# A change to a kernel

A Trainium2 kernel in raw Bass for eight cores. Each change is traced through the code before it is run; then its result is given, and at the end why.

## The inputs

From the reference program:

~~~python
D_MODEL = 1024
BATCH = 4
SEQ = 4096
DEPTH = 1
HEAD_DIM = 64
HEADS_PER_GROUP = D_MODEL // 128
ATT_GROUPS = ((128, 1), (512, 4), (2048, 16))
N_ATT_GROUPS = len(ATT_GROUPS)
N_ATT_HEADS = N_ATT_GROUPS * HEADS_PER_GROUP
ATT_WIDTH = N_ATT_HEADS * HEAD_DIM
ATT_OUT_WIDTH = HEADS_PER_GROUP * HEAD_DIM
ROT_DIM = HEAD_DIM // 4
ROPE_THETA = 500000.0
Q_BLOCK = 128
POOL_WINDOWS = (2, 4, 8, 16)
POOL_GROUPS = len(POOL_WINDOWS)
POOL_GROUP_WIDTH = D_MODEL // 8
POOL_WIDTH = POOL_GROUPS * POOL_GROUP_WIDTH
IN_WIDTH = 3 * ATT_WIDTH + POOL_WIDTH + 2 * D_MODEL
D_FF = -(-8 * D_MODEL // (3 * 256)) * 256
NORM_EPS = 1e-6
kernel_name = "hybrid_dilated_attn_pool_gated_block"
def setup_inputs(seed: int = 0) -> dict:
    key = jax.random.key(seed)
    ks = jax.random.split(key, 16)
    f32 = jnp.float32
    def dense(k, shape, fan_in):
        return jax.random.normal(k, shape, f32) * (fan_in ** -0.5)
    def gain(k, shape):
        return jnp.ones(shape, f32) + 0.02 * jax.random.normal(k, shape, f32)
    return {
        "x": jax.random.normal(ks[0], (BATCH, SEQ, D_MODEL), f32),
        "norm_mix": gain(ks[1], (DEPTH, D_MODEL)),
        "w_in": dense(ks[2], (DEPTH, D_MODEL, IN_WIDTH), D_MODEL),
        "w_pool_group": dense(ks[3], (DEPTH, POOL_GROUPS, POOL_GROUP_WIDTH, POOL_GROUP_WIDTH), POOL_GROUP_WIDTH),
        "pool_scale": gain(ks[4], (DEPTH, POOL_WIDTH)),
        "w_att_branch": dense(ks[5], (DEPTH, ATT_OUT_WIDTH, D_MODEL), ATT_OUT_WIDTH),
        "w_pool_branch": dense(ks[6], (DEPTH, POOL_WIDTH, D_MODEL), POOL_WIDTH),
        "w_out": dense(ks[7], (DEPTH, D_MODEL, D_MODEL), D_MODEL),
        "norm_ffn": gain(ks[8], (DEPTH, D_MODEL)),
        "w_ffn_gate": dense(ks[9], (DEPTH, D_MODEL, D_FF), D_MODEL),
        "w_ffn_up": dense(ks[10], (DEPTH, D_MODEL, D_FF), D_MODEL),
        "w_ffn_down": dense(ks[11], (DEPTH, D_FF, D_MODEL), D_FF),
        "norm_final": gain(ks[12], (D_MODEL,)),
    }
~~~

## The kernel

This version passes the check below. Parts that the changes do not touch are left out, as marked.

~~~python
import numpy as np
import concourse.bass as bass
import concourse.mybir as mybir
from concourse.bass_utils import run_bass_kernel_spmd
from contextlib import ExitStack
F32 = mybir.dt.float32
BF16 = mybir.dt.bfloat16
ALU = mybir.AluOpType
AF = mybir.ActivationFunctionType
D = 1024
S = 4096
NT = 2048
DFF = 2816
NJ = 22
# ... lines 15 to 18 left out
UT_H, UT_O, ATT = 0, 8192, 16384
CST, MSK, ONE = 20480, 20608, 21120
A0 = 21248
QK_OFF = (A0, A0 + 3744, A0 + 7968)
V_OFF = (A0 + 2112, A0 + 6048, A0 + 11040)
ACC = A0 + 14112
WP = A0 + 18208
PT = A0 + 21280
RP, RPS, RT1, RT2 = A0 + 22816, A0 + 23584, A0 + 24352, A0 + 24736
# ... lines 28 to 34 stand in the diff
WO = (A0 + 3072, A0 + 24352, A0 + 28192, A0 + 28704, A0 + 29216, A0 + 30912, A0 + 31424, MSK)
ACTT, RS2 = 8192, 19456
FT, SQ2 = ACC, A0
WGU = (RING, A0 + 3744, A0 + 5792)
WD = (A0 + 7840, A0 + 28192)
SIL = A0 + 10656
OST = (A0 + 27168, A0 + 27680, A0 + 2048, A0 + 2560)
LQK = (4224, 4608, 6144)
TOFF = (0, 2112, 4416)
PIECES = ((1536, 512), (2048, 512), (2560, 512), (3072, 512), (3584, 512), (1024, 512), (512, 512), (0, 512))
class Tok:
    __slots__ = ("sem", "val")
    def __init__(self, sem, val):
        self.sem, self.val = sem, val
# ... lines 49 to 51 left out
class Prog:
    ENGS = ("pe", "act", "dve", "pool", "sp")
    CE = ("pe", "act", "dve", "pool")
    def __init__(self, nc, es):
        self.nc, self.es = nc, es
        self.ops = {e: [] for e in self.ENGS}
        self.esem = {e: es.enter_context(nc.semaphore("es_" + e)) for e in self.CE}
        self.ecnt = {e: 0 for e in self.CE}
# ... lines 60 to 62 left out
    def dsem(self):
        self.nsem += 1
        return DSem(self.es.enter_context(self.nc.semaphore(f"ds{self.nsem}")))
    def _waits(self, eng, after):
        waits = []
        for t in after:
# ... lines 69 to 74 left out
            waits.append((t.sem, t.val))
        return waits
    def op(self, eng, fn, after=()):
        waits = self._waits(eng, after)
        self.ecnt[eng] += 1
        self.ops[eng].append((waits, fn, (self.esem[eng], 1)))
        return Tok(self.esem[eng], self.ecnt[eng])
    def dma(self, q, out, in_, ds, after=()):
        waits = self._waits(q, after)
        ds.cnt += 16
        self.ops[q].append((waits, lambda e: e.dma_start(out=out, in_=in_), (ds.sem, 16)))
        t = Tok(ds.sem, ds.cnt)
        self.dma_out.append(t)
        return t
    def wait(self, eng, after):
        waits = self._waits(eng, after)
        if waits:
            self.ops[eng].append((waits, None, None))
    def barrier(self):
# ... lines 94 to 97 left out
        toks = [Tok(self.esem[e], self.ecnt[e]) for e in self.CE if self.ecnt[e] > 0] + list(best.values())
        self.dma_out = []
        for e in self.ENGS:
            self.wait(e, toks)
    def emit(self):
        with self.nc.Block() as block:
            for e, deco in (("pe", block.tensor), ("act", block.scalar), ("dve", block.vector),
                            ("pool", block.gpsimd), ("sp", block.sync)):
                ops = self.ops[e]
                def body(eng, ops=ops):
                    for waits, fn, inc in ops:
                        for s, v in waits:
                            eng.wait_ge(s, v)
                        if fn is not None:
                            ins = fn(eng)
                            if inc is not None:
                                ins.then_inc(inc[0], inc[1])
                deco(body)
# ... lines 116 to 132 left out
def build_program():
    nc = bass.Bass("TRN2", target_bir_lowering=False)
    dr = lambda n, s, k="ExternalInput": nc.dram_tensor(n, list(s), F32, kind=k).ap()
    T = dict(
        x=dr("x", [128, 8 * 4096]), w_in=dr("w_in", [128, 8 * 7168]), tab=dr("tab", [128, 7488]), cst=dr("cst", [128, 128]),
        msk=dr("msk", [128, 1024]), wpg=dr("wpg", [128, 512]), wab=dr("wab", [128, 4 * D]), wpb=dr("wpb", [128, 4 * D]),
        wout=dr("wout", [128, 8 * D]), wgu=dr("wgu", [128, 16 * DFF]), wd=dr("wd", [128, 8 * DFF]),
        oT=dr("oT", [D, NT], "ExternalOutput"),
        rin=nc.dram_tensor("rin", [2, 32 * 6144], BF16, kind="Internal").ap(),
        rout=nc.dram_tensor("rout", [2, 32 * 6144], BF16, kind="Internal").ap())
    with ExitStack() as es:
        P = Prog(nc, es)
# ... lines 145 to 147 left out
def _body(nc, es, P, T):
    x, w_in, tab, cst, msk, wpg, wab, wpb, wout, wgu, wd, oT, rin, rout = [
        T[k] for k in ("x", "w_in", "tab", "cst", "msk", "wpg", "wab", "wpb", "wout", "wgu", "wd", "oT", "rin", "rout")]
    nview = [0]
    def at(name, off, n, dt):
        return nc.alloc_sbuf_tensor_at(name, [128, n], dt, offset=BASE + 4 * off)[:, :]
    ps_s = es.enter_context(nc.psum_tensor("ps_s", [128, 1024], F32))
    ps_o = es.enter_context(nc.psum_tensor("ps_o", [128, 1024], F32))
    ps_p = es.enter_context(nc.psum_tensor("ps_p", [128, 2048], F32))
    PSB = [ps_s[:, 0:512], ps_s[:, 512:1024], ps_o[:, 0:512], ps_o[:, 512:1024]] + \
          [ps_p[:, 512 * i:512 * i + 512] for i in range(4)]
    def f32(name, off, n):
        nview[0] += 1
        return at(f"{name}{nview[0]}", off, n, F32)
    def bf(name, off, n):
        nview[0] += 1
        return at(f"{name}{nview[0]}", off, n, BF16)
    def mm(out, lhsT, rhs, start, stop, after=()):
        return P.op("pe", lambda e: e.matmul(out, lhsT=lhsT, rhs=rhs, start=start, stop=stop), after)
    def mmx(out, lhsT, rhs, start, stop, after=()):
        return P.op("pe", lambda e: e.matmul(out, lhsT=lhsT, rhs=rhs, start=start, stop=stop,
                                             skip_group_check=True), after)
    def act(out, in_, func, after=(), **kw):
        return P.op("act", lambda e: e.activation(out=out, in_=in_, func=func, **kw), after)
    def tt(out, in0, in1, op, after=()):
        return P.op("dve", lambda e: e.tensor_tensor(out=out, in0=in0, in1=in1, op=op), after)
    def stt(out, in0, scalar, in1, op0, op1, after=()):
        return P.op("dve", lambda e: e.scalar_tensor_tensor(out=out, in0=in0, scalar=scalar, in1=in1,
                                                            op0=op0, op1=op1), after)
# ... lines 177 to 179 left out
    cstv = at("cst_s", CST, 128, F32)
    mskv = at("msk_s", MSK, 1024, BF16)
    onev = at("one_s", ONE, 128, BF16)
    tabv = at("tab_s", TABO, 7488, BF16)
    wpv = [at(f"wp{i}", o, 3072, BF16).rearrange("p (c n) -> p c n", c=8) for i, o in enumerate((WP, WP + 1536, WP2))]
    t_cst = P.dma("sp", cstv, cst, P.dsem())
    t_one = P.op("dve", lambda e: e.memset(onev, 1.0))
    def tile_of(w, o, c, n):
        return w[:, o:o + c * n].rearrange("p (c n) -> p c n", c=c)
    d_wp = [P.dsem() for _ in range(3)]
    d_tab = [P.dsem() for _ in range(3)]
    t_wp = [P.dma("pool", wpv[u], tile_of(w_in, 3072 * u, 8, 384), d_wp[u]) for u in range(2)]
    t_msk = P.dma("pool", mskv, msk, P.dsem())
    def load_tab(g, after):
        c = slice(TOFF[g], TOFF[g] + LQK[g] // 2)
        return P.dma("pool", tabv[:, c], tab[:, c], d_tab[g], after=after)
    bank_free = [None] * 4
    nbank = [0]
    def take_bank():
        k = nbank[0] % 4
        nbank[0] += 1
        return k, PSB[4 + k]
# ... lines 202 to 212 stand in the diff
    def squares(i):
# ... lines 214 to 221 stand in the diff
        k, ps = take_bank()
        t = None
        for c in range(8):
            t = mm(ps[:, 0:n], onev, u_of(i)[:, c, :], c == 0, c == 7, after=[ts[c], t_one, bank_free[k]])
        r = rsv[i % 2][:, 0:n]
        t_ln = act(r, ps[:, 0:n], AF.Ln, after=[t, t_cst, t_u[i - 2] if i > 1 else None], scale=1.0 / D,
                   bias=cstv[:, 96:97])
        bank_free[k] = t_ln
        t = act(r, r, AF.Exp, after=[t_ln], scale=-0.5)
        for c in range(8):
            t_uc[i][c] = t_u[i] = stt(u_of(i)[:, c, :], piece[i][:, c, :], cstv[:, c:c + 1], r, ALU.mult, ALU.mult,
                                      after=[t])
    qk = [at(f"qk{g}", QK_OFF[g], LQK[g], BF16) for g in range(3)]
    vs = [at(f"v{g}", V_OFF[g], NBLK[g] * 192, BF16).rearrange("p (b k) -> p b k", k=192) for g in range(3)]
    acc = [at(f"acc{e}", ACC + 2048 * e, 2048, F32) for e in range(2)]
# ... lines 237 to 245 stand in the diff
        t_ones[g] = P.op("dve", lambda e: e.memset(vs[g][:, :, 64:128], 1.0), after)
    slot_free = [None] * 3
    t_v = [None] * 12
    t_rope = [None] * 12
    def qk_item(u, wcol, src, col, n, dst, d, i_src=None):
        def emit():
            k, ps = take_bank()
            t = None
            for c in range(8):
                t = mm(ps[:, 0:n], wpv[u % 3][:, c, wcol:wcol + 128], src[:, c, col:col + n], c == 0, c == 7,
                       after=[t_wp[u], bank_free[k], t_uc[i_src][c] if i_src is not None else None])
            bank_free[k] = act(dst, by_residue(ps[:, 0:n], d), AF.Copy, after=[t, slot_free[u % 3]])
        return emit
    def v_item(u, batch, i_src=None):
        g = u % 3
        d = GROUPS[g][1]
        def emit():
            k, ps = take_bank()
            t = None
            for i, (b, src, s0) in enumerate(batch):
                for c in range(8):
                    t = mm(ps[:, i * 128:(i + 1) * 128], src[:, c, s0:s0 + 127 * d + 1:d], wpv[u % 3][:, c, 256:384],
                           c == 0, c == 7, after=[t_wp[u], bank_free[k], t_uc[i_src][c] if i_src is not None else None])
            nb, b0 = len(batch), batch[0][0]
            by = batch[1][0] - b0 if nb > 1 else 1
            outv = vs[g][:, b0:b0 + by * (nb - 1) + 1:by, :].rearrange("p b (h k) -> p b h k", k=64)[:, :, 0:3:2, :]
            inv = ps[:, 0:nb * 128].rearrange("p (b h k) -> p b h k", b=nb, h=2)
            if u < 2:
                t_v[u] = bank_free[k] = P.op("dve", lambda e: e.tensor_copy(out=outv, in_=inv), [t, slot_free[g]])
            else:
                t_v[u] = bank_free[k] = act(outv, inv, AF.Copy, after=[t, slot_free[g]])
        return emit
    d_r = [P.dsem() for _ in range(4)]
    rope_free = [None]
    def rope_gather(u):
# ... lines 281 to 285 left out
        t_q = Tok(P.esem["act"], P.ecnt["act"])
        for e in range(2):
            t = P.dma("sp", rows[16 * e:16 * e + 16, :], qk[g][64 * e:64 * e + 16, :], d_r[0], after=[t_q])
        t2 = P.dma("sp", rp[:, 0:n // 4], fine, d_r[1], after=[t, rope_free[0]])
        for e in range(2):
            for h in range(2):
                o, i = 64 * e + 32 * h, 64 * e + 32 - 32 * h
                t2 = P.dma("sp", rps[o:o + 32, 0:n // 4], fine[i:i + 32, :], d_r[1])
        return t2
    def rope_turn(u, t_in):
# ... lines 296 to 317 stand in the diff
        rope_free[0] = ts
    def v_blocks(g):
        d = GROUPS[g][1]
        blocks = []
        for b in range(16):
            r, qb = divmod(b, 16 // d)
            blocks.append((b, uto, r + 128 * d * qb))
        for r in range(d):
            blocks.append((16 + r, uth, 2048 - 128 * d + r))
# ... lines 327 to 331 left out
    def halo_item(u, m=0, i_src=None):
        g = u % 3
        d = GROUPS[g][1]
        h = 128 * d
        if g == 2:
            return qk_item(u, 128, uth, 512 * m, 512, own_dst(qk[g][:, 4096:6144], d, m), d, i_src)
        return qk_item(u, 128, uth, 2048 - h, h, by_residue_dst(qk[g][:, 4096:4096 + h], d), d, i_src)
# ... lines 339 to 353 left out
    pend = []
# ... lines 355 to 384 left out
    def weighted(item):
        u, s, i, t_m = item
        g = u % 3
        sp = u // 3
        m = s // 2
        tl = None
        for q, (b, pb) in enumerate(step_blocks(g, s)):
            for e in range(2):
                c = 256 * (s % 2) + 128 * q
                o = ps_o[:, 512 * e + c:512 * e + c + 128]
                p0 = 512 * e + 256 * q
                mmx(o, vs[g][:, pb, 64 * e:64 * e + 128], pts[i][:, p0:p0 + 128], s % 2 == 0 and q == 0, False,
                    after=[t_m, t_v[u], t_ones[g], o_free[e]])
                tl = mmx(o, vs[g][:, b, 64 * e:64 * e + 128], pts[i][:, p0 + 128:p0 + 256], False,
                         s % 2 == 1 and q == 1)
        pt_free[i] = tl
        if s == 7:
            slot_free[g] = tl
        if s % 2 == 0:
            return
        for e in range(2):
            po = ps_o[:, 512 * e:512 * e + 512]
            av = chunk_view(acc[e], g, m)
            if g == 0:
                acc_t[e] = o_free[e] = act(av, po, AF.Copy, after=[tl, att_done[m]])
            else:
                acc_t[e] = o_free[e] = tt(av, chunk_cont(po, g), av, ALU.add, after=[tl, acc_t[e]])
        if u % 3 == 2 and m == 3:
            for c in range(4):
                norm_q.append((sp, c))
    def finish(sp, c):
        j = c % 2
        nt = ntm[j]
        cols = slice(512 * c, 512 * c + 512)
        den = [acc[0][64:128, cols], acc[1][0:64, cols]]
        t = None
        for e in range(2):
            t = act(nt[64 * e:64 * e + 64, :], den[e], AF.Ln, after=[acc_t[0], acc_t[1], nt_free[j]])
        t = act(nt, nt, AF.Exp, after=[t], scale=-1.0)
        for e in range(2):
            pr = slice(64 * e, 64 * e + 64)
            att_done[c] = tt(att[pr, sp, cols], acc[e][pr, cols], nt[pr, :], ALU.mult, after=[t])
        nt_free[j] = att_done[c]
# ... lines 428 to 452 stand in the diff
            do_step()
        while pend and pend[0][0] <= u:
            weighted(pend.pop(0))
    def load_wp(u, after=None):
        t_wp.append(P.dma("pool", wpv[u % 3], tile_of(w_in, 3072 * u, 8, 384), d_wp[u % 3],
                          after=[Tok(P.esem["pe"], P.ecnt["pe"]), t_rope[u - 2], t_rope[u - 1]] if after is None else after))
    zw = [at(f"zw{gz}", WP + 512 * gz, 1024, BF16).rearrange("p (c n) -> p c n", c=8) for gz in range(4)]
    wpgv = at("wpgs", WP + 2048, 512, BF16)
    ones_of(0)
    ones_of(1)
    t_ld = [load_piece(i) for i in range(3)]
    b0, b1, b2 = v_blocks(0), v_blocks(1), v_blocks(2)
    sq = [squares(0)]
# ... lines 466 to 476 stand in the diff
        if k == 1:
# ... lines 478 to 484 stand in the diff
        m = i - 1
        todo = [own_item(0, 0, m, i), own_item(0, 1, m, i), own_item(1, 0, m, i), own_item(1, 1, m, i),
                v_item(0, b0[4 * m:4 * m + 4], i), v_item(1, b1[m:16:4], i)]
        for k, item in enumerate(todo):
            run(item, {1: 0, 3: 1}.get(k) if i == 4 else None)
            behind(k, i)
    slot_free[2] = t_u[5]
    ones_of(2, [t_u[5]])
    load_wp(3)
# ... lines 494 to 496 left out
    for k, item in enumerate(far):
# ... lines 498 to 503 left out
    for u in range(3, 12):
        retire(u - 3)
        items, nqk = unit_items(u)
        for k, item in enumerate(items):
            run(item, u if k == nqk - 1 else None)
        if u + 3 < 12:
            load_wp(u + 3)
        if u == 9:
            t_pe = Tok(P.esem["pe"], P.ecnt["pe"])
            t_zw = [P.dma("pool", zw[gz], tile_of(w_in, 36864 + 1024 * gz, 8, 128), P.dsem(), after=[t_pe])
                    for gz in range(3)]
        if u == 10:
            t_pe = Tok(P.esem["pe"], P.ecnt["pe"])
            t_zw.append(P.dma("pool", zw[3], tile_of(w_in, 36864 + 3072, 8, 128), P.dsem(), after=[t_pe]))
# ... lines 518 to 526 stand in the diff
    for gz in range(4):
        for c in range(8):
            t_halo = mm(psh[:, 16 * gz:16 * gz + 16], zw[gz][:, c, :], uth[:, c, 2032:2048], c == 0, c == 7,
                        after=[t_zw[gz], bank_free[kh]])
    halo_tok = [act(zbuf[gz][0][:, 0:16], psh[:, 16 * gz:16 * gz + 16], AF.Copy, after=[t_halo]) for gz in range(4)]
# ... lines 532 to 543 stand in the diff
            z, zn = zbuf[gz][kb], zbuf[gz][1 - kb]
            k, psz = take_bank()
            t = None
            for c in range(8):
                t = mm(psz[:], zw[gz][:, c, :], uto[:, c, cols], c == 0, c == 7, after=[bank_free[k]])
# ... lines 549 to 572 stand in the diff
        k, psp = take_bank()
        pre_free[gz] = mm(psp[:], wpgv[:, gz * 128:(gz + 1) * 128], pre[gz], True, True,
                          after=[t_p, t_wpg, bank_free[k]])
        t_pl[0] = bank_free[k] = act(poolt[gz][:, cols], psp[:], AF.Copy, after=[pre_free[gz], t_it, slot_free[0]],
                                     scale=cstv[:, 24 + gz:25 + gz])
    merged = bf("merged_", MERGED, 8 * 2048).rearrange("p (c t) -> p c t", c=8)
    ring = []
    for i in range(2):
        o = RING + 1536 * i
        ring.append((bf("ga_", o, 1024).rearrange("p (c n) -> p c n", c=8),
                     bf("gp_", o + 512, 1024).rearrange("p (c n) -> p c n", c=8),
                     bf("ab_", o + 1024, 512).rearrange("p (c n) -> p c n", c=4),
                     bf("pb_", o + 1280, 512).rearrange("p (c n) -> p c n", c=4)))
    sig = [[f32("sig_", SIG + (2 * i + k) * 512, 512) for k in range(2)] for i in range(2)]
    m12 = [[f32("m12_", M12 + (2 * i + k) * 512, 512) for k in range(2)] for i in range(2)]
    d_rg = [P.dsem(), P.dsem()]
    t_ring = [None] * 8
    def load_ring(dc, after):
        i = dc % 2
        ga, gp, ab, pb = ring[i]
        P.dma("pool", ga, tile_of(w_in, 40960 + 2048 * dc, 8, 128), d_rg[i], after=after)
# ... lines 594 to 606 stand in the diff
            pool_mm()
    while pend:
        weighted(pend.pop(0))
        if b1_pend:
            pool_mm()
    while b1_pend:
        pool_mm()
    while norm_q:
        finish(*norm_q.pop(0))
    def all_toks():
        return [Tok(P.esem[e], P.ecnt[e]) for e in P.CE]
    t_b1 = all_toks()
    P.wait("sp", t_b1)
# ... lines 620 to 629 stand in the diff
    t_mg = {}
    iters = [(dc, tg) for dc in range(8) for tg in range(4)]
    def gates(it):
        dc, tg = iters[it]
        s = it % 2
        ga, gp = ring[dc % 2][0:2]
        cols = slice(tg * 512, tg * 512 + 512)
        bA, bP = PSB[4 * s], PSB[4 * s + 1]
# ... lines 638 to 644 left out
    def branches(it):
        dc, tg = iters[it]
        s = it % 2
        ab, pb = ring[dc % 2][2:4]
        cols = slice(tg * 512, tg * 512 + 512)
# ... lines 650 to 655 left out
        t_m1 = tt(m12[s][0], bYA[:], sig[s][0], ALU.mult, after=[tYA, pfree[s][0], mfree[s]])
        t_m2 = tt(m12[s][1], bYP[:], sig[s][1], ALU.mult, after=[tYP, pfree[s][1]])
        pfree[s][2], pfree[s][3] = t_m1, t_m2
        sgfree[s] = t_m2
        t_mg[tg] = mfree[s] = tt(merged[:, dc, cols], m12[s][0], m12[s][1], ALU.add, after=[t_m1, t_m2])
    gates(0)
    for it in range(32):
        if it + 1 < 32:
            gates(it + 1)
# ... lines 665 to 670 stand in the diff
    ftv = bf("ftv_", FT, 8 * 1024).rearrange("p (c t) -> p c t", c=8)
    wguv = [bf("wguv_", o, 4096).rearrange("p (c n) -> p c n", c=8) for o in WGU]
    wdv = [bf("wdv_", o, 5632).rearrange("p (j n) -> p j n", j=NJ) for o in WD]
    sq2 = bf("sq2_", SQ2, 4096).rearrange("p (c t) -> p c t", c=8)
    sil = [f32("sil_", SIL + i * 512, 512) for i in range(2)]
    ost = [f32("ost_", o, 512) for o in OST]
    d_g = [P.dsem() for _ in range(3)]
    d_d = [P.dsem() for _ in range(2)]
    d_out = [P.dsem() for _ in range(4)]
    gfree = [[t_b2pe], [], []]
    dfree = [[], []]
    ostfree = [None] * 4
    out_toks = []
    C = dict(gi=0, di=0, oi=0, ofree2=[None] * 4)
    def norm_a(src_fn, after):
        return [act(sq2[:, c, :], src_fn(c), AF.Square, after=after) for c in range(8)]
    def norm_b(ts, psb, rsv, free=None):
        t = None
        for c in range(8):
            t = mm(psb[:], onev, sq2[:, c, :], c == 0, c == 7, after=[ts[c], t_one, free])
        t_ln = act(rsv, psb[:], AF.Ln, after=[t, t_cst], scale=1.0 / D, bias=cstv[:, 96:97])
        t_ex = act(rsv, rsv, AF.Exp, after=[t_ln], scale=-0.5)
        return t, t_ln, t_ex
    def make_c1(pp, first_after, ft_after):
        st = {}
        def src(tl_):
            tg = 2 * pp + tl_
            return lambda c: ht[c][:, tg * 512:tg * 512 + 512]
        def fin(tl_, t_ex):
            tg = 2 * pp + tl_
            for c in range(8):
                st["t_ft"] = stt(ftv[:, c, tl_ * 512:tl_ * 512 + 512], ht[c][:, tg * 512:tg * 512 + 512],
                                 cstv[:, 8 + c:9 + c], rs2[tl_], ALU.mult, ALU.mult, after=[t_ex] + list(ft_after))
        def s0():
            st["ts"] = norm_a(src(0), first_after() if callable(first_after) else first_after)
        def s1():
            t_mm, t_ln, t_ex = norm_b(st["ts"], PSB[0], rs2[0], C.get("free01"))
            fin(0, t_ex)
            st["ts"] = norm_a(src(1), [t_mm, Tok(P.esem["dve"], P.ecnt["dve"])])
        def s2():
# ... lines 711 to 744 stand in the diff
        for jb in range(11):
            if pp == 0 and jb == 0 and C.get("alt") is not None:
                wblk, t_w, i = C["alt"][0], C["alt"][1], None
            else:
                i = C["gi"] % 3
                C["gi"] += 1
                wblk = wguv[i]
                t_w = P.dma("pool", wblk, tile_of(wgu, 4096 * jb, 8, 512), d_g[i], after=gfree[i])
            for jj in range(2):
                j = 2 * jb + jj
                for tl_ in range(2):
                    lc = slice(tl_ * 512, tl_ * 512 + 512)
# ... lines 757 to 760 left out
                    for c in range(8):
                        tG = mm(bG[:], wblk[:, c, jj * 256:jj * 256 + 128], ftv[:, c, lc], c == 0, c == 7,
                                after=[t_w, t_ft, gufree[s][0]])
                    for c in range(8):
                        tU_ = mm(bU[:], wblk[:, c, jj * 256 + 128:jj * 256 + 256], ftv[:, c, lc], c == 0, c == 7,
                                 after=[gufree[s][1]])
                    t_s = act(sil[s], bG[:], AF.Silu, after=[tG, silfree[s]])
                    gufree[s][0] = t_s
# ... lines 769 to 787 stand in the diff
            C["di"] += 1
            t_w = P.dma("pool", wdv[i], tile_of(wd, 5632 * db, NJ, 256), d_d[i], after=dfree[i])
            for dd in range(2):
                dc = 2 * db + dd
                for tl_ in range(2):
                    tg = 2 * pp + tl_
                    cols = slice(tg * 512, tg * 512 + 512)
                    lc = slice(tl_ * 512, tl_ * 512 + 512)
                    b = it % 4
                    it += 1
                    t = None
                    for j in range(NJ):
# ... lines 800 to 817 stand in the diff
    steps, st0 = make_c1(0, all_toks, [])
    bfree = pfree[0][2:4] + pfree[1]
    it = 0
    for tg in range(4):
        cols = slice(tg * 512, tg * 512 + 512)
        for dc in range(8):
            b = it % 6
            it += 1
            t = None
            for c in range(8):
                t = mm(PSB[2 + b][:], wo[dc][:, c, :], merged[:, c, cols], c == 0, c == 7, after=[t_wo[dc], bfree[b], t_mg[tg]])
            bfree[b] = tt(ht[dc][:, cols], PSB[2 + b][:], ht[dc][:, cols], ALU.add, after=[t, t_h])
        if tg < 3:
# ... lines 831 to 862 stand in the diff
            best[id(t_.sem)] = t_
    P.wait("sp", list(best.values()))
_NC_CACHE = {}
def _host_consts(hf):
    f32 = np.float32
    inv_freq = 500000.0 ** (-(np.arange(0, 16, 2, dtype=np.float64)) / 16.0)
    pos = np.concatenate([np.arange(2048) + (hf - 1) * 2048, np.arange(2048) + hf * 2048]).astype(np.float64)
    ang = pos[None, :] * inv_freq[:, None]
    cs, sn = np.cos(ang).astype(f32), np.sin(ang).astype(f32)
    tab = np.zeros((128, 7488), f32)
    for g, (_, d) in enumerate(GROUPS):
# ... lines 874 to 876 left out
        cols = np.concatenate([own, own, halo])
        n = len(cols) // 4
        for p in range(128):
            row, quarter = (p // 4) % 16, p % 4
            at = cols[quarter * n:quarter * n + n]
# ... lines 882 to 889 left out
def make_in_maps(x, norm_mix, w_in, w_pool_group, pool_scale, w_att_branch, w_pool_branch,
# ... lines 891 to 894 left out
    cols = []
    for sp in range(4):
# ... lines 897 to 910 left out
    wd = tiled(np.asarray(w_ffn_down, f32)[0], np.arange(D), 256)
# ... lines 912 to 914 left out
    wout = tiled(np.asarray(w_out, f32)[0], np.arange(D), 128)
# ... lines 916 to 931 left out
        for gz in range(4):
# ... lines 933 to 952 left out
~~~

## The check

Each version is built for the chip and then run in the instruction-level simulator with its race detector on. The run must end, and the outputs must be finite and agree with the reference within bounds. A version can fail by a data race, a semaphore race, a deadlock, NaN or inf, wrong values, a read of memory that it has not written, or a refusal by the build. The simulator fills memory that was never written with NaN and refuses most reads of bytes that still belong to an earlier tile.

## Change 1, to the kernel above

~~~diff
--- before.py
+++ after.py
@@ -28,7 +28,6 @@
 TABO = A0 + 25120
 NTMP = A0 + 28864
 WP2 = A0 + 29888
-RTD = A0 + 31424
 POOLT = (A0, A0 + 1024, A0 + 2048, WP2)
 MERGED, HT4, HT5 = A0 + 3744, A0 + 11936, A0 + 18208
 SIG, M12, RING = ACC, ACC + 2048, TABO
@@ -202,11 +201,16 @@
     xbuf = [at("xs0", ATT, 4096, F32), at("xs1", ACC, 4096, F32), at("xs2", QK_OFF[2], 4096, F32)]
     rsv = [at(f"rs{j}", NTMP + 512 * j, 512, F32) for j in range(2)]
     d_x = [P.dsem() for _ in PIECES]
+    d_xh = [[P.dsem(), P.dsem()] for _ in range(2)]
     t_u = [None] * len(PIECES)
     t_uc = [[None] * 8 for _ in PIECES]
     piece = [xbuf[i % 3].rearrange("p (c t) -> p c t", c=8) for i in range(8)]
     def load_piece(i):
-        return P.dma("sp" if i < 5 else "pool", piece[i], tile_of(x, 4096 * i, 8, 512), d_x[i], after=[t_u[i - 3]] if i > 2 else [])
+        after = [t_u[i - 3]] if i > 2 else [t_wp[1]] if i else []
+        if i > 1:
+            return [P.dma("sp" if i < 5 else "pool", piece[i], tile_of(x, 4096 * i, 8, 512), d_x[i], after=after)] * 2
+        return [P.dma("sp", piece[i][:, 4 * h:4 * h + 4, :], tile_of(x, 4096 * i + 2048 * h, 4, 512), d_xh[i][h],
+                      after=after) for h in range(2)]
     def u_of(i):
         t0, n = PIECES[i]
         return uth[:, :, t0:t0 + n] if t0 < 2048 else uto[:, :, t0 - 2048:t0 - 2048 + n]
@@ -214,8 +218,8 @@
         ts = []
         for c in range(8):
             o, p = u_of(i)[:, c, :], piece[i][:, c, :]
-            ts.append(tt(o, p, p, ALU.mult, after=[t_ld[i]]) if i == 0 and c % 2 else
-                      act(o, p, AF.Square, after=[t_ld[i]]))
+            ts.append(tt(o, p, p, ALU.mult, after=[t_ld[i][c // 4]]) if i == 0 and c % 2 else
+                      act(o, p, AF.Square, after=[t_ld[i][c // 4]]))
         return ts
     def normalize(i, ts):
         n = PIECES[i][1]
@@ -237,9 +241,6 @@
     pts = [at(f"pt{i}", PT + 512 * i, 1024, BF16) for i in range(3)]
     rp, rps = at("rp", RP, 1536, BF16), at("rps", RPS, 1536, BF16)
     rt1, rt2 = at("rt1", RT1, 384, F32), at("rt2", RT2, 384, F32)
-    rtd = {0: (at("rtd0", RTD, 264, F32), at("rtd1", RTD + 264, 264, F32)),
-           11: (at("rtd2", TABO, 384, F32), at("rtd3", TABO + 384, 384, F32))}
-    rtd_free = [[]]
     ntm = [at(f"ntm{i}", NTMP + 512 * i, 512, F32) for i in range(2)]
     t_ones = [None] * 3
     def ones_of(g, after=()):
@@ -296,22 +297,18 @@
         g = u % 3
         n = LQK[g]
         h = n // 16
-        both = u in (0, 11)
-        t = dict(pool=None, dve=None)
+        t = None
+        def op(out, in0, in1, f, after):
+            return P.op("pool", lambda e: e.tensor_tensor(out=out, in0=in0, in1=in1, op=f), after)
         for j in range(4):
-            en = "dve" if both and j > 1 else "pool"
-            a, b = (rt1, rt2) if en == "pool" else rtd[u]
-            def op(out, in0, in1, f, after):
-                return P.op(en, lambda e: e.tensor_tensor(out=out, in0=in0, in1=in1, op=f), after)
             c = slice(j * h, j * h + h)
             tc = tabv[:, TOFF[g] + j * h:TOFF[g] + j * h + h]
             tsn = tabv[:, TOFF[g] + n // 4 + j * h:TOFF[g] + n // 4 + j * h + h]
-            t1 = op(a[:, 0:h], rp[:, c], tc, ALU.mult, [t_in, t_tab[g], t[en]] + rtd_free[0])
-            t2 = op(b[:, 0:h], rps[:, c], tsn, ALU.mult, [t[en]])
-            t[en] = op(rp[:, c], a[:, 0:h], b[:, 0:h], ALU.add, [t1, t2])
-        rtd_free[0] = [t["pool"]] if u == 10 else []
+            t1 = op(rt1[:, 0:h], rp[:, c], tc, ALU.mult, [t_in, t_tab[g], t])
+            t2 = op(rt2[:, 0:h], rps[:, c], tsn, ALU.mult, [t])
+            t = op(rp[:, c], rt1[:, 0:h], rt2[:, 0:h], ALU.add, [t1, t2])
         s = rout[u % 2, 0:32 * n]
-        ts = P.dma("pool", s.rearrange("(p x) -> p x", x=n // 4), rp[:, 0:n // 4], d_r[2], after=[t["pool"], t["dve"]])
+        ts = P.dma("pool", s.rearrange("(p x) -> p x", x=n // 4), rp[:, 0:n // 4], d_r[2], after=[t])
         rows = s.rearrange("(q x) -> q x", x=n)
         for e in range(2):
             t_rope[u] = P.dma("pool", qk[g][64 * e:64 * e + 16, :], rows[16 * e:16 * e + 16, :], d_r[3], after=[ts])
@@ -428,25 +425,24 @@
     steps = [(u, s) for u in range(12) for s in range(8)]
     ready = [None] * 12
     n_item = [0]
-    credit = [0.0]
-    RATE = [0.66]
+    since, need, spread = [0], [1], [1]
     LAG = 15
     def do_step():
+        if len(pend) > 1:
+            weighted(pend.pop(0))
         u, s = steps.pop(0)
         scores(u, s)
-        if len(pend) > 2:
-            weighted(pend.pop(0))
         if norm_q:
             finish(*norm_q.pop(0))
+        since[0], need[0] = 0, 1 + s % 2 * spread[0]
     def run(item, u_done=None):
         item()
         n_item[0] += 1
         if u_done is not None:
             rope_turn(u_done, rope_gather(u_done))
             ready[u_done] = n_item[0] + LAG
-        credit[0] = min(credit[0] + RATE[0], 1.5)
-        if credit[0] >= 1.0 and steps and ready[steps[0][0]] is not None and ready[steps[0][0]] <= n_item[0]:
-            credit[0] -= 1.0
+        since[0] += 1
+        if since[0] >= need[0] and steps and ready[steps[0][0]] is not None and ready[steps[0][0]] <= n_item[0]:
             do_step()
     def retire(u):
         while steps and steps[0][0] <= u:
@@ -466,11 +462,11 @@
     normalize(0, sq[0])
     t_ld.append(load_piece(3))
     sq.append(squares(1))
-    for item in (halo_item(1, 0, 0), halo_item(0, 0, 0), v_item(1, b1[16:20], 0), v_item(0, b0[16:17], 0)):
+    for item in (halo_item(0, 0, 0), v_item(0, b0[16:17], 0), halo_item(1, 0, 0), v_item(1, b1[16:20], 0)):
         run(item)
     normalize(1, sq[1])
     t_ld.append(load_piece(4))
-    load_wp(2, [t_ld[3]])
+    load_wp(2, [t_ld[3][1]])
     t_tab = []
     sq.append(squares(2))
     def behind(k, i):
@@ -478,7 +474,7 @@
             normalize(i + 1, sq[i + 1])
             if i + 4 < 8:
                 t_ld.append(load_piece(i + 4))
-                t_tab.append(load_tab(i - 1, [t_ld[i + 3]]))
+                t_tab.append(load_tab(i - 1, [t_ld[i + 3][1]]))
         if k == 3 and i + 2 < 8:
             sq.append(squares(i + 2))
     for i in range(1, 5):
@@ -518,9 +514,10 @@
             t_wpg = P.dma("pool", wpgv, wpg, P.dsem())
     zbuf = [[f32("zbuf_", (2 * i + k) * 528, 528) for k in range(2)] for i in range(4)]
     tab2 = {"dve": [f32("ta_", 4224 + 528 * i, 528) for i in range(2)],
-            "pool": [f32("tp_", 5280 + 528 * i, 528) for i in range(2)]}
-    t16 = f32("t16_", 6336, 16)
-    pre = [bf("pre_", 6352 + i * 256, 512) for i in range(4)]
+            "pool2": [f32("tp_", 5280 + 528 * i, 528) for i in range(2)],
+            "pool3": [f32("tp_", 6336 + 528 * i, 528) for i in range(2)]}
+    t16 = f32("t16_", 7392, 16)
+    pre = [bf("pre_", 7408 + i * 256, 512) if i < 3 else bf("pre_", WP2 + 1024, 512) for i in range(4)]
     poolt = [bf("poolt_", POOLT[gz], 2048) for gz in range(4)]
     t_it = Tok(P.esem["pe"], P.ecnt["pe"])
     kh, psh = take_bank()
@@ -532,12 +529,24 @@
     bank_free[kh] = halo_tok[3]
     pre_free = [None] * 4
     zb_free = [[None, None] for _ in range(4)]
-    tab_last = dict(dve=None, pool=None)
+    tab_last = dict(dve=None, pool2=None, pool3=None)
     b1_pend = []
     t_pl = [None]
+    late = []
+    def subtract(gz, kb, cur, z, t_c, en, cols, tg):
+        t_p = stt(pre[gz], cur[:, 16:528], 1.0 / 2 ** (gz + 1), z[:, 16:528], ALU.mult, ALU.subtract,
+                  after=[t_c, pre_free[gz]])
+        if tg == 0:
+            t_f = tt(t16, cur[:, 16:32], cstv[:, 28 + gz * 16:28 + gz * 16 + 16], ALU.mult, after=[t_p])
+            t_p = tt(pre[gz][:, 0:16], t16, z[:, 16:32], ALU.subtract, after=[t_f])
+        zb_free[gz][kb] = t_p
+        tab_last[en] = t_p
+        b1_pend.append((gz, cols, t_p))
     def z_item(tg, gz):
         def emit():
-            if len(b1_pend) > 3:
+            while late and late[0][0] <= 4 * tg + gz:
+                subtract(*late.pop(0)[1])
+            if len(b1_pend) > 2:
                 pool_mm()
             cols = slice(tg * 512, tg * 512 + 512)
             kb = tg % 2
@@ -549,24 +558,22 @@
             t_z = act(z[:, 16:528], psz[:], AF.Copy, after=[t, zb_free[gz][kb]])
             bank_free[k] = t_z
             t_hn = act(zn[:, 0:16], z[:, 512:528], AF.Copy, after=[t_z, zb_free[gz][1 - kb]])
-            en = "pool" if gz > 1 else "dve"
+            en = f"pool{gz}" if gz > 1 else "dve"
             cur, lo, sh, t_c = z, 0, 1, t_z
             for lvl in range(gz + 1):
                 nxt, nlo = tab2[en][lvl % 2], lo + sh
                 o, a, b = nxt[:, nlo:528], cur[:, nlo:528], cur[:, nlo - sh:528 - sh]
-                t_c = P.op(en, lambda e, o=o, a=a, b=b: e.tensor_tensor(out=o, in0=a, in1=b, op=ALU.add),
+                t_c = P.op(en[0:4] if gz > 1 else en, lambda e, o=o, a=a, b=b: e.tensor_tensor(out=o, in0=a, in1=b, op=ALU.add),
                            [t_c, halo_tok[gz], tab_last[en]])
                 cur, lo = nxt, nlo
                 sh *= 2
-            t_p = stt(pre[gz], cur[:, 16:528], 1.0 / 2 ** (gz + 1), z[:, 16:528], ALU.mult, ALU.subtract,
-                      after=[t_c, pre_free[gz]])
-            if tg == 0:
-                t_f = tt(t16, cur[:, 16:32], cstv[:, 28 + gz * 16:28 + gz * 16 + 16], ALU.mult, after=[t_p])
-                t_p = tt(pre[gz][:, 0:16], t16, z[:, 16:32], ALU.subtract, after=[t_f])
-            zb_free[gz][kb] = t_p
-            tab_last[en] = t_p
+            tab_last[en] = t_c
             halo_tok[gz] = t_hn
-            b1_pend.append((gz, cols, t_p))
+            last = [gz, kb, cur, z, t_c, en, cols, tg]
+            if gz < 2:
+                subtract(*last)
+            else:
+                late.append((4 * tg + (4 if gz == 2 else 6), last))
         return emit
     def pool_mm():
         gz, cols, t_p = b1_pend.pop(0)
@@ -594,13 +601,15 @@
         P.dma("pool", gp, tile_of(w_in, 40960 + 2048 * dc + 1024, 8, 128), d_rg[i])
         P.dma("pool", ab, tile_of(wab, 512 * dc, 4, 128), d_rg[i])
         t_ring[dc] = P.dma("pool", pb, tile_of(wpb, 512 * dc, 4, 128), d_rg[i])
-    t_rp = [Tok(P.esem["pool"], P.ecnt["pool"]), t_rope[11], Tok(P.esem["dve"], P.ecnt["dve"])]
+    t_rp = [Tok(P.esem["pool"], P.ecnt["pool"]), t_rope[11]]
     load_ring(0, t_rp)
     load_ring(1, t_rp)
-    RATE[0] = 0.95
+    spread[0] = 0
     for tg in range(4):
         for gz in range(4):
             run(z_item(tg, gz))
+    while late:
+        subtract(*late.pop(0)[1])
     while steps:
         do_step()
         if b1_pend:
@@ -620,10 +629,7 @@
     ht = [f32("ht_", (UT_H + c * 2048) if c < 4 else HT4 if c == 4 else HT5 + 2048 * (c - 5), 2048) for c in range(8)]
     d_h = P.dsem()
     x_own = x[:, 4096:20480].rearrange("p (m c t) -> p m c t", m=4, c=8)
-    t_h = [P.dma("sp", ht[c].rearrange("p (m t) -> p m t", m=4), x_own[:, :, c, :], d_h) for c in range(8)][7]
     wo = [bf("wo_", WO[i], 1024).rearrange("p (c n) -> p c n", c=8) for i in range(8)]
-    P.wait("pool", t_b1)
-    t_wo = [P.dma("pool", wo[dc], tile_of(wout, 1024 * dc, 8, 128), P.dsem()) for dc in range(8)]
     sgfree = [None, None]
     mfree = [None, None]
     pfree = [[s_free[0], s_free[0], o_free[0], o_free[1]], list(bank_free)]
@@ -665,6 +671,12 @@
         branches(it)
         if it % 4 == 3 and it // 4 + 2 < 8:
             load_ring(it // 4 + 2, [Tok(P.esem["pe"], P.ecnt["pe"])])
+        if it == 7:
+            t_h = [P.dma("sp", ht[c].rearrange("p (m t) -> p m t", m=4), x_own[:, :, c, :], d_h, after=[t_ring[3]])
+                   for c in range(8)][7]
+        if it == 15:
+            P.wait("pool", t_b1)
+            t_wo = [P.dma("pool", wo[dc], tile_of(wout, 1024 * dc, 8, 128), P.dsem()) for dc in range(8)]
     t_b2pe = Tok(P.esem["pe"], P.ecnt["pe"])
     actt = bf("actt_", ACTT, NJ * 1024).rearrange("p (j t) -> p j t", j=NJ)
     rs2 = [f32("rs2_", RS2, 512), f32("rs2_", RS2 + 512, 512)]
@@ -711,34 +723,47 @@
             t_mm, t_ln, t_ex = norm_b(st["ts"], PSB[1], rs2[1], C.get("free01"))
             fin(1, t_ex)
         return [s0, s1, s2], st
-    def make_c4(pp):
-        st = {}
-        def src(tl_):
-            tg = 2 * pp + tl_
-            return lambda c: ht[c][:, tg * 512:tg * 512 + 512]
-        def fin(tl_, t_ex):
-            tg = 2 * pp + tl_
-            cols = slice(tg * 512, tg * 512 + 512)
-            for c in range(8):
-                k = C["oi"] % 4
-                C["oi"] += 1
-                t_o = stt(ost[k], ht[c][:, cols], cstv[:, 16 + c:17 + c], rs2[tl_], ALU.mult, ALU.mult,
-                          after=[t_ex, ostfree[k]])
-                ostfree[k] = P.dma("sp", oT[c * 128:(c + 1) * 128, cols], ost[k], d_out[k], after=[t_o])
-                out_toks.append(ostfree[k])
-        def s0():
-            st["ts"] = norm_a(src(0), all_toks())
-        def s1():
-            t_mm, t_ln, t_ex = norm_b(st["ts"], PSB[4], rs2[0])
-            C["ofree2"][0] = t_ln
-            fin(0, t_ex)
-            st["ts"] = norm_a(src(1), [t_mm])
-        def s2():
-            t_mm, t_ln, t_ex = norm_b(st["ts"], PSB[5], rs2[1])
-            C["ofree2"][1] = t_ln
-            fin(1, t_ex)
-        return [s0, s1, s2]
-    def c2(pp, t_ft, hooks):
+    def final_parts():
+        st = dict(first=None, mm=None, sq=[])
+        def ht_of(tg, c):
+            return ht[c][:, tg * 512:tg * 512 + 512]
+        def squares2(tg, c):
+            def emit():
+                if st["first"] is None:
+                    st["first"] = all_toks()
+                for k in (c, c + 1):
+                    st["sq"].append(act(sq2[:, k, :], ht_of(tg, k), AF.Square, after=st["first"] + [st["mm"]]))
+            return emit
+        def sums(tg):
+            def emit():
+                for c in range(8):
+                    t = mm(PSB[4 + tg], onev, sq2[:, c, :], c == 0, c == 7, after=[st["sq"][8 * tg + c], t_one])
+                st["mm"] = t
+            return emit
+        def roots():
+            for tg in range(2):
+                t = act(rs2[tg], PSB[4 + tg], AF.Ln, after=[st["mm"], t_cst], scale=1.0 / D, bias=cstv[:, 96:97])
+                C["ofree2"][tg] = t
+                st["r"] = act(rs2[tg], rs2[tg], AF.Exp, after=[t], scale=-0.5)
+        def scale2(tg, c):
+            def emit():
+                for k in (c, c + 1):
+                    i = C["oi"] % 4
+                    C["oi"] += 1
+                    t = stt(ost[i], ht_of(tg, k), cstv[:, 16 + k:17 + k], rs2[tg], ALU.mult, ALU.mult,
+                            after=[st["r"], ostfree[i]])
+                    ostfree[i] = P.dma("sp", oT[k * 128:(k + 1) * 128, tg * 512:tg * 512 + 512], ost[i], d_out[i],
+                                       after=[t])
+                    out_toks.append(ostfree[i])
+            return emit
+        parts = []
+        for tg in range(2):
+            parts += [squares2(tg, c) for c in range(0, 8, 2)] + [sums(tg)]
+        parts += [roots]
+        for tg in range(2):
+            parts += [scale2(tg, c) for c in range(0, 8, 2)]
+        return parts
+    def c2(pp, t_ft, parts):
         gufree = [[None, None], [None, None]]
         silfree = [None, None]
         it = 0
@@ -769,19 +794,12 @@
                     t_a = tt(actt[:, j, lc], bU[:], sil[s], ALU.mult, after=[tU_, t_s])
                     gufree[s][1] = t_a
                     silfree[s] = t_a
+                    if parts:
+                        parts.pop(0)()
             if i is not None:
                 gfree[i] = [Tok(P.esem["pe"], P.ecnt["pe"])]
-            if jb in hooks:
-                hooks[jb]()
-    def c3(pp, hooks, stats=None):
+    def c3(pp, hooks):
         t_act = Tok(P.esem["dve"], P.ecnt["dve"])
-        spend = []
-        sq_free = [None] * 8
-        def stat_mm():
-            t_sq, k, tl_s, dc_s = spend.pop(0)
-            sq_free[k] = mm(PSB[tl_s][:], onev, sq2[:, k, :], dc_s == 0, dc_s == 7,
-                            after=[t_sq, t_one] + list(stats.get("pre", [])))
-            stats["last"][tl_s] = sq_free[k]
         it = 0
         for db in range(4):
             i = C["di"] % 2
@@ -800,18 +818,62 @@
                         t = mm(PSB[4 + b][:], wdv[i][:, j, dd * 128:dd * 128 + 128], actt[:, j, lc], j == 0, j == NJ - 1,
                                after=[t_w, t_act, C["ofree2"][b]])
                     C["ofree2"][b] = tt(ht[dc][:, cols], PSB[4 + b][:], ht[dc][:, cols], ALU.add, after=[t])
-                    if stats is not None:
-                        k = stats["n"] % 8
-                        stats["n"] += 1
-                        t_sq = act(sq2[:, k, :], ht[dc][:, cols], AF.Square, after=[C["ofree2"][b], sq_free[k]])
-                        spend.append((t_sq, k, tl_, dc))
-                        if len(spend) > 2:
-                            stat_mm()
             dfree[i] = [Tok(P.esem["pe"], P.ecnt["pe"])]
             if db in hooks:
                 hooks[db]()
-        while spend:
-            stat_mm()
+    def c3_last():
+        t_act = Tok(P.esem["dve"], P.ecnt["dve"])
+        t_pe = Tok(P.esem["pe"], P.ecnt["pe"])
+        wds = [wdv[0], wdv[1]] + [bf("wdl_", o, 5632).rearrange("p (j n) -> p j n", j=NJ) for o in (WGU[1], FT)]
+        t_wd = [P.dma("pool", wds[db], tile_of(wd, 5632 * db, NJ, 256), P.dsem(), after=dfree[db] if db < 2 else [t_pe])
+                for db in range(4)]
+        t_tab2 = act(cstv[:, 97:98], cstv[:, 96:97], AF.Ln, after=[t_cst])
+        ostl = ost + [f32("ostl_", WGU[0] + 512 * i, 512) for i in range(4)] + sil
+        fin_q, fk, last_stat, st_free = [], [0], [None], [t_pe]
+        it = 0
+        ostf = [ostfree[k] for k in range(4)] + [None] * 6
+        od = d_out + [P.dsem() for _ in range(6)]
+        for pi, (t0, n) in enumerate(((1024, 512), (1536, 256), (1792, 256))):
+            lc = slice(t0 - 1024, t0 - 1024 + n)
+            cols = slice(t0, t0 + n)
+            kst = PSB[pi % 2][:, 0:n]
+            pend_sq = []
+            t_st = None
+            def stat():
+                k, t_sq = pend_sq.pop(0)
+                return mm(kst, onev, sq2[:, k, 0:n], k == 0, k == 7, after=[t_sq, t_one, st_free[0]])
+            for dc in range(8):
+                b = it % 4
+                it += 1
+                w = wds[dc // 2]
+                t = None
+                for j in range(NJ):
+                    t = mm(PSB[4 + b][:, 0:n], w[:, j, dc % 2 * 128:dc % 2 * 128 + 128], actt[:, j, lc], j == 0, j == NJ - 1,
+                           after=[t_wd[dc // 2], t_act, C["ofree2"][b]])
+                C["ofree2"][b] = tt(ht[dc][:, cols], PSB[4 + b][:, 0:n], ht[dc][:, cols], ALU.add, after=[t])
+                pend_sq.append((dc, act(sq2[:, dc, 0:n], ht[dc][:, cols], AF.Square,
+                                        after=[C["ofree2"][b], t_tab2, last_stat[0]])))
+                if len(pend_sq) > 2:
+                    t_st = stat()
+                if fin_q:
+                    fin_q.pop(0)()
+            while pend_sq:
+                t_st = stat()
+            last_stat[0] = t_st
+            r = rs2[pi % 2][:, 0:n]
+            t_ln = act(r, kst, AF.Ln, after=[t_st], scale=1.0 / D, bias=cstv[:, 96:97])
+            t_ex = act(r, r, AF.Exp, after=[t_ln], scale=-0.5)
+            for dc in range(8):
+                def fin(dc=dc, r=r, cols=cols, n=n, t_ex=t_ex):
+                    k = fk[0] % 10
+                    fk[0] += 1
+                    t_o = stt(ostl[k][:, 0:n], ht[dc][:, cols], cstv[:, 16 + dc:17 + dc], r, ALU.mult, ALU.mult,
+                              after=[t_ex, ostf[k]])
+                    ostf[k] = P.dma("sp", oT[dc * 128:(dc + 1) * 128, cols], ostl[k][:, 0:n], od[k], after=[t_o])
+                    out_toks.append(ostf[k])
+                fin_q.append(fin)
+        while fin_q:
+            fin_q.pop(0)()
     wgu_alt = bf("wgu_alt_", ACTT + 18 * 512, 4096).rearrange("p (c n) -> p c n", c=8)
     C["alt"] = (wgu_alt, P.dma("pool", wgu_alt, tile_of(wgu, 0, 8, 512), P.dsem(), after=[t_b2pe]))
     C["free01"] = pfree[0][1]
@@ -831,32 +893,14 @@
             steps[tg]()
     t_b3pe = Tok(P.esem["pe"], P.ecnt["pe"])
     gfree[1] = gfree[2] = [t_b3pe]
-    c2(0, Tok(P.esem["dve"], P.ecnt["dve"]), {})
+    c2(0, Tok(P.esem["dve"], P.ecnt["dve"]), [])
     t_c2pe = Tok(P.esem["pe"], P.ecnt["pe"])
     steps1, st1 = make_c1(1, all_toks(), [t_c2pe])
     steps1[0]()
     c3(0, {0: steps1[1], 1: steps1[2]})
-    steps4 = make_c4(0)
-    steps4[0]()
-    c2(1, st1["t_ft"], {0: steps4[1], 1: steps4[2]})
-    t_pre = all_toks()
-    fstats = dict(n=0, last=[None, None], pre=t_pre)
-    P.wait("act", t_pre)
-    c3(1, {}, stats=fstats)
-    for tl_ in range(2):
-        tg = 2 + tl_
-        cols = slice(tg * 512, tg * 512 + 512)
-        t_ln = act(rs2[tl_], PSB[tl_][:], AF.Ln, after=[fstats["last"][tl_], t_cst], scale=1.0 / D, bias=cstv[:, 96:97])
-        t_ex = act(rs2[tl_], rs2[tl_], AF.Exp, after=[t_ln], scale=-0.5)
-        for c in range(8):
-            k16 = tl_ * 8 + c
-            if k16 < 4:
-                slot, dsem_, pre_ = ost[k16], d_out[k16], [ostfree[k16]]
-            else:
-                slot, dsem_, pre_ = f32("ost_", WGU[(k16 - 4) // 4] + (k16 % 4) * 512, 512), d_out[k16 % 4], []
-            t_o = stt(slot, ht[c][:, cols], cstv[:, 16 + c:17 + c], rs2[tl_], ALU.mult, ALU.mult,
-                      after=[t_ex] + pre_)
-            out_toks.append(P.dma("sp", oT[c * 128:(c + 1) * 128, cols], slot, dsem_, after=[t_o]))
+    parts = final_parts()
+    c2(1, st1["t_ft"], parts)
+    c3_last()
     best = {}
     for t_ in out_toks:
         if id(t_.sem) not in best or best[id(t_.sem)].val < t_.val:
~~~

### Trace

1. Hunks in order.
 - The `RTD` constant goes.
 - `load_piece` splits pieces 0 and 1 into halves on `d_xh[i][h]` and returns a list; the readers index it.
 - `rtd` goes, and `rope_turn` runs only on the Pool engine with `rt1`/`rt2`.
 - The pacing of `do_step`/`run` changes: `since`, `need`, `spread`, with `weighted` before `scores`.
 - The halo items are reordered.
 - Pool-branch scratch changes: separate `pool2`/`pool3` tables, `t16` at 7392, `pre[3]` at `WP2 + 1024`.
 - A `late` queue with `subtract` appears, and the `b1_pend` limit falls from 3 to 2.
 - `t_rp` loses its DVE token, and `while late` follows the z loop.
 - The `t_h` loads move to it 7 and the `t_wo` loads to it 15.
 - `final_parts` and `c3_last` replace `make_c4` and the stats tail.

2. Piece loads. Each half has its own semaphore, reaching 16. Chunk c waits `t_ld[i][c // 4]`, and half h covers chunks 4h to 4h+3, so the match is exact. From piece 2 on the same token is given twice. `load_wp` and `load_tab` take `[1]`, which is a Tok. Each load has its own count.

3. Rope. For g=2, h = 6144/16 = 384, the size of `rt1`. Does the first multiply of a unit overwrite `rt1` while the previous unit's add reads it? The multiply waits `t_in`. That gather waits `rope_free[0]`, the store `ts`, which waits the last add. Inside a unit each multiply waits `t`. The ring at `TABO` is now preceded only by Pool reads of the table, which the Pool token in `t_rp` covers.

4. Attention pacing. `pend` is cut to 1 before `scores` and is 2 after. Three `pts` slots suffice. After `weighted(2,7)` the queue holds finishes 0..3, one per step. `weighted(3,1)` overwrites acc chunk 0 one step later at the earliest, with `att_done[0]` set; chunk 1 follows two steps later. The inner lines of `scores` are left out.

5. Scratch map in words.
 - zbuf 0..4224, dve tables ..5280, pool2 ..6336, pool3 ..7392, t16 ..7408, and pre[0..2] 7408..8176, below 8192.
 - pre[3] is WP2+1024..1280, past poolt[3]'s 1024 words. It overlaps the old `wpv[2]`, whose unit-11 matmuls precede the z matmul that `t_c` depends on; matmuls complete in order.
 - `WO[5]` is A0+30912, the same words as pre[3], but its load follows `P.wait("pool", t_b1)`.

6. Tables and zbuf under delay. subtract(tg,2) is emitted at index 4tg+4 and subtract(tg,3) at 4tg+6. The next users are at 4tg+6 and 4tg+7. Both therefore see `tab_last` and `zb_free` already updated.

7. Is `pre[gz]` protected? `subtract` waits `pre_free[gz]`, which only `pool_mm` sets when it is emitted. So mm(tg,gz) must be emitted before subtract(tg+1,gz). The queue, with the late subtracts first, then at most one pop, then the immediate append:
 - n0, n1: [00,01]. n2, n3: unchanged.
 - n4: 02 is appended, 00 pops, 10 is appended: [01,02,10].
 - n5: 01 pops: [02,10,11]. n6: 03 is appended, 02 pops: [10,11,03]. n7: 10 pops: [11,03].
 - n8: 12 in, 11 out, 20 in: [03,12,20]. n9: 03 out: [12,20,21]. n10: 13 in, 12 out: [20,21,13]. n11: 20 out: [21,13].
 - n12: 22 in, 21 out, 30 in: [13,22,30]. n13: 13 out: [22,30,31]. n14: 23 in, 22 out: [30,31,23]. n15: 30 out: [31,23].
 Up to here every subtract finds its predecessor popped.

8. The tail. `late` now holds 32 and 33. `while late: subtract(*late.pop(0)[1])` calls no `pool_mm`. subtract(3,2) finds mm(2,2), popped at n14. subtract(3,3) writes `pre[3]` with `pre_free[3]` still the token of mm(1,3), popped at n13. Item 23 is still queued, and its matmul, reading `pre[3]`, is emitted afterwards. That matmul waits `t_p` of (2,3), `t_wpg` and `bank_free[k]`. The DVE write of (3,3) waits its `t_c` and the mm(1,3) token. Neither names the other.

9. Does something else order the two? That depends on what PE waits on before mm(2,3).
 - Taking unit 11 as 12 qk and 8 v items (the item list is left out), rope 11 is issued at item 12, so `ready[11]` falls at item 27, z index 6.
 - Unit 10's steps fit in unit 11's items 10..20.
 - With `need` 1, unit 11's eight steps run at z indices 6..13, so `steps` is empty at the tail and `pend` holds (11,6),(11,7).
 - The tail emits weighted(11,6), mm(3,1), weighted(11,7), mm(2,3). The weighted matmuls wait `o_free`, set by the add of (11,5) at z index 13, before subtract(3,3) in DVE order.
 - `bank_free` comes from ACT copies tied to PE and to older subtracts.
 Nothing makes mm(2,3) follow the write, and nothing makes the write wait for mm(2,3). If more steps did remain, a later DVE add in `o_free` could put the read after the write, which would give wrong values for tg 2, gz 3.

10. The old code subtracted at once inside `z_item`, after that item's pop. The delayed tail subtract lacks such a pop, so the gap is new.

11. Moved loads. `t_ring[3]` is set at it 7 before `t_h` uses it. `sp` still waits `t_b1`, and the eight ht loads share one semaphore whose final count is used. All users of `t_h` and `t_wo` come after the 32 iterations.

12. `c3_last`. `st_free[0]` is never updated, so does pi=2 write PSB[0] under the pi=0 Ln? Its matmul waits a Square issued later on ACT, which is strict FIFO and counted. `rs2[0]`'s eight pi=0 readers are emitted during pi=1, before the DVE adds that pi=2's Ln depends on. WGU[0] as output staging occupies A0+25120..27168, ending where OST[0] begins. The weight buffers WGU[1] and FT wait `t_pe`.

13. Weighing. The one fault is `pre[3]` at the tail: a DVE write of (3,3) against the PE read of (2,3). By the item count the two are unordered. Four Pool adds delay the write, so the values may even come out right, while a race detector should report the pair. Wrong values are second, if other waits happen to order the read last. The forecast is a data race.

Verdict before the run: it fails with a data race (chance of passing: 5 in 100).

### Result

The version failed with a data race.

~~~text
RaceCondition: Single-core race (core 0)
WRITE(pre_19_98) without proper synchronization with prior op READ(pre_19_98) which is PE instruction #4942, but this WRITE is only synchronized with PE instructions through #4924.
Prior Instruction I-5607 :  PE Matmult out=[dt.float32@ps_p_set+1024:[[2048, 128], [1, 512]]] in=[dt.bfloat16@pre_19_98_set:[[512, 128], [1, 512]], dt.bfloat16@wpgs_79_set+384:[[512, 128], [1, 128]]] start_tensor_calc=True stop_tensor_calc=True tile_size=(128, 128) tile_position=(0, 0)  update:S[es_pe]++1
Current Instruction I-11595 : DVE TensorScalarPtr out=[dt.bfloat16@pre_19_98_set:[[512, 128], [1, 512]]] in=[dt.float32@tp_14_93_set+16:[[528, 128], [1, 512]], 0.0625, dt.float32@zbuf_8_87_set+16:[[528, 128], [1, 512]]] op0=AluOpType.mult reverse0=False op1=AluOpType.subtract reverse1=False apply_transpose=False is_tensor_scalar_addr=False is_scalar_tensor_tensor=True is_tensor_tensor_scan=False negate_second_output=False  update:S[es_dve]++1
~~~

## Trying a fix

Step 8 found it: the write to `pre_19_98` is `subtract(3,3)`, with scale 0.0625 and `zbuf_8_87`. PE #4942 is item 23's matmul, `wpgs` offset 384. The 17 matmuls of step 9's tail order separate it from #4924, the last z matmul. That matmul must be emitted first.

~~~diff
--- before.py
+++ after.py
@@ -535,4 +535,6 @@
     late = []
     def subtract(gz, kb, cur, z, t_c, en, cols, tg):
+        while any(q[0] == gz for q in b1_pend):
+            pool_mm()
         t_p = stt(pre[gz], cur[:, 16:528], 1.0 / 2 ** (gz + 1), z[:, 16:528], ALU.mult, ALU.subtract,
                   after=[t_c, pre_free[gz]])
~~~

Before `subtract(3,3)` the queue [31, 23, 32] drains to [32], so `pre_free[3]` becomes the token of the matmul that reads item 23, and the DVE write waits for it. Every other subtract finds no entry of its group and pops nothing. The popped matmuls wait only on subtracts emitted earlier, so no cycle of waits appears. The remaining risk is a second fault in the moved loads or in `c3_last`, which the race may have hidden. Chance of passing: 87 in 100.

The patched version passed the check.

The run confirms the patch, though not on a chip. It cures the race. In the forecast, "wait only on subtracts emitted earlier" is false: they also wait for `t_wpg` and `bank_free[k]`. The 17 matmuls rest on step 9's left-out item list. The cost: (3,1) and (2,3) no longer alternate with the tail's `weighted` calls, though (3,2) and (3,3) can. No other `subtract` call needs mending.

## Why change 1 failed

A free token made at emission protects a buffer only if the reader is emitted before the next write. Before the change the limit of 3 popped each group's previous item, four places back, before that group's next subtract.

A chip is exposed too: the Trainium skill's architecture page says engines run in parallel and synchronize only through semaphores, so DVE may overwrite `pre[3]` before PE has read it.

The trace in hindsight. The forecast was right. Steps 7 and 8 decided it, and their queue recounts correctly to [(3,1), (2,3)] before the tail. Step 9 assumed unit 11's item list, which is left out. Its order, `weighted`, (3,1), `weighted`, (2,3), gives 8 + 1 + 8 + 1 = 18, exactly 4942 - 4924, so the result supports it and its view that no steps remain. Step 4 is false in "one step later at the earliest": after finish 0, emitted in the step that scores (3,1), `weighted(3,1)` comes at the step that scores (3,3), two steps later; its conclusion stands. Step 13's remark that values "may even come out right" is a guess no run shows. The patched version passed, so the check found no second fault behind the race.

To carry over. When a buffer's write is deferred and its free token is set only when the reader is emitted, run the reader queue through the final drain and check that each write finds the previous reader already emitted.
